# A change to a kernel

A Trainium2 kernel in raw Bass. Each change is traced through the code before it is run; then its result is given, and at the end why.

## The inputs

From the reference program:

~~~python
D_MODEL = 1024
BATCH = 1
SEQ = 512
DEPTH = 1
GRID_W = 64
CTX_LEN = 256
EPS = 1e-6
N_MOD = 6
SSD_EXPAND = 2
D_SSD = SSD_EXPAND * D_MODEL
SSD_HEADDIM = 64
SSD_HEADS = D_SSD // SSD_HEADDIM
SSD_GROUPS = 4
SSD_HPG = SSD_HEADS // SSD_GROUPS
SSD_STATE = 128
SSD_CONV = 3
SSD_CHUNK = 128
D_BC = SSD_GROUPS * SSD_STATE
D_XBC = D_SSD + 2 * D_BC
DT_MIN = 1e-3
DT_MAX = 1e-1
ATT_HEADS = 16
ATT_KV_HEADS = 4
ATT_GROUP = ATT_HEADS // ATT_KV_HEADS
ATT_HEADDIM = 64
WINDOW = 128
ATT_BLOCK = 128
D_Q = ATT_HEADS * ATT_HEADDIM
D_KV = ATT_KV_HEADS * ATT_HEADDIM
ROPE_BASE = 10000.0
D_FF = 2816
FFN_CONV = 3
N_BRANCH = 2
Z0 = 0
XBC0 = Z0 + D_SSD
DT0 = XBC0 + D_XBC
Q0 = DT0 + 2 * SSD_HEADS
K0 = Q0 + D_Q
V0 = K0 + D_KV
G0 = V0 + D_KV
D_IN = G0 + N_BRANCH * D_MODEL
CHUNK = 64
MEM_LEN = 256
NEG = -1e30
FOX_HEAD_DIM = 64
D_FOX = 3 * D_MODEL // 4
FOX_HEADS = D_FOX // FOX_HEAD_DIM
Q_BLOCK = 128
D_S5 = 3 * D_MODEL // 4
S5_GROUP = 16
S5_GROUPS = D_S5 // S5_GROUP
def setup_inputs(seed=0):
    out = dict(first_inputs(seed))
    for name, value in second_inputs(seed + 1).items():
        if name != "x":
            out[name + "_2"] = value
    return out
def setup_inputs(seed=0):
    import zlib
    import numpy as np
    out = dict(_drawn_inputs(seed))
    spreads = {}
    factors = {'ctx': 3.76,
     'b_mod': 5.101,
     'norm1_g': 4.253,
     'norm2_g': 3.496,
     'ssd_conv_b': 8.0,
     'ssd_d': 51.156,
     'ssd_norm_g': 6.457,
     'att_sink': 8.0,
     'ffn_conv_b': 8.0,
     'g_norm_2': 8.0,
     'g_mem_norm_2': 8.0,
     'g_final_2': 8.349,
     'b_merge_2': 41.701,
     'lam_re_2': 64.0,
     'lam_im_2': 64.0,
     'log_step_2': 62.712,
     's5_b_re_2': 64.0,
     's5_b_im_2': 64.0,
     's5_c_re_2': 64.0,
     's5_c_im_2': 64.0,
     'b_glu_2': 64.0}
    for name, (base, spread) in spreads.items():
        noise = np.random.default_rng([zlib.crc32(name.encode()), seed]).standard_normal(out[name].shape)
        drawn = base * np.exp(spread * noise) if base else spread * noise
        out[name] = __import__('jax').numpy.asarray(drawn.astype(out[name].dtype))
    for name, factor in factors.items():
        out[name] = (out[name] * factor).astype(out[name].dtype)
    return out
~~~

## The kernel

This version passes the check below. Parts that the changes do not touch are left out, as marked.

~~~python
from contextlib import ExitStack
import numpy as np
import concourse.bass as bass
from concourse import mybir
ALU = mybir.AluOpType
ACT = mybir.ActivationFunctionType
F32 = mybir.dt.float32
F32R = mybir.dt.float32r
BF16 = mybir.dt.bfloat16
AXX = mybir.AxisListType.X
P = 128
EPS = 1e-6
# ... lines 13 to 15 left out
AHEAD = 2
# ... lines 17 to 36 left out
    def wait_ge(self, points):
        for name, v in points:
            if self.seen.get(name, 0) < v:
                self.seen[name] = v
                self.e.wait_ge(self.sems[name], v)
# ... lines 42 to 44 left out
    def __init__(self, table, sems, sem, name, engine=None, by=1):
        sems[name] = sem
        self.table, self.sem, self.name, self.engine, self.by, self.n = table, sem, name, engine, by, 0
    def mark(self, *events):
        self.n += self.by
        if self.engine is not None:
            self.engine.recent = (self.name, self.n)
        for k in events:
            self.table.points.setdefault(k, []).append((self.name, self.n))
        return self.sem, self.by
# ... lines 55 to 63 left out
        before, self.users[k] = self.users[k], use
# ... lines 65 to 77 left out
    at, done, out = [0] * len(tasks), [0.0] * len(tasks), []
# ... lines 79 to 217 left out
    last = [(SHARE["gf"], [("gf", 5)]), (0.0, [("gfout", 5)])]
# ... lines 219 to 329 left out
    first, rest = window_steps()
# ... lines 331 to 385 left out
QUARTERS = {"a11b11": (0, 0), "a12b21": (4, 0), "s4b22": (4, 256)}
# ... lines 387 to 430 left out
    if g is None or s in DUO:
# ... lines 432 to 434 left out
class Plan:
    def __init__(self):
        self.order = order()
        self.blocks, self.first, self.upto, self.pair, self.loads = [], {}, [], [], []
# ... lines 439 to 477 left out
        first = [self.first[s] for s in self.order[a:b] if s in self.first]
        lo, hi = min(first) + AHEAD, max(first) + AHEAD + 1
        own = {self.first[s] for s in (("mk", 2), ("mk", 3), ("mv", 1, 0), ("mv", 1, 1), ("o2", 1), ("o2", 3), ("o2", 5), ("o2", 7)) if s in self.first}
        self.low = ["dve" if lo <= p < hi or p in own else "pool" for p in range(len(self.blocks))]
def program(nc, A, out, plan, before):
    ctx = ExitStack()
    with ctx:
        table, sems = Table(), {}
        def signal(name, engine=None, by=1):
            return Signal(table, sems, ctx.enter_context(nc.semaphore(name)), name, engine, by)
        def at(*event):
            return before.points[event] if before else []
# ... lines 490 to 496 left out
        PE, ACTE, DVE, POOL, SP = (Engine(e, sems, n) for e, n in (
            (nc.tensor, "PE"), (nc.scalar, "ACT"), (nc.vector, "DVE"), (nc.gpsimd, "POOL"), (nc.sync, "SP")))
        FOUR = (PE, ACTE, DVE, POOL)
        gemm_done, mod_done, sums_done, turned = (signal(n, PE) for n in ("gemm_done", "mod_done", "sums_done", "turned"))
        ssd_done, scores_done, mixed, s5_done = (signal(n, PE) for n in ("ssd_done", "scores_done", "mixed", "s5_done"))
        w_high, x_high, a_moved, a_func, a_step = (signal(n, ACTE) for n in ("w_high", "x_high", "a_moved", "a_func", "a_step"))
        v_wlow, v_xlow, v_moved, v_made, v_step = (signal(n, DVE) for n in ("v_wlow", "v_xlow", "v_moved", "v_made", "v_step"))
# ... lines 504 to 522 left out
        def small(name, shape, dt=F32):
            n = int(np.prod(shape[1:])) * (2 if dt == BF16 else 4)
            o = cursor[0]
            cursor[0] += (n + 31) // 32 * 32
            assert cursor[0] <= 50 * 1024
            return nc.alloc_sbuf_tensor_at(name, shape, dt, offset=384 + o)
        ps = ctx.enter_context(nc.psum_tensor("ps", [P, 8, 512], F32))
# ... lines 530 to 537 left out
        nst = small("nst", [P, 9, 8])
        power = small("power", [P, 1])
        tmp16 = small("tmp16", [P, 16])
        sink3, sinkt, pick3 = sbuf("sink3", [P, 16], 223.25, BF16), sbuf("sinkt", [P, 2, 16], 223.28125, BF16), sbuf("pick3", [P, 1], 223.34375, BF16)
        modS = small("modS", [P, 48, 2])
        A1 = small("A1", [P, 8, 2])
        A2 = small("A2", [P, 8])
        pk_ = small("pk_", [P, 17, 24])
# ... lines 546 to 592 left out
        sml = sbuf("small", [P, 8, 4], 214.25)
# ... lines 594 to 637 left out
        dd5 = small("dd5", [P, 6, 16])
# ... lines 639 to 650 left out
        as_time = lambda x: x.rearrange("p (j t) -> p j t", t=8)
        quads = lambda x: x.rearrange("p (i j) -> p i j", j=64)
        X2 = sbuf("X2", [P, 4, 1024], 134)
        T_h = [sbuf(f"T{n}h", [P, 4, 256], kb, F32R)[:, :, :] for n, kb in enumerate((134, 142, 50))] + [H_h[:, 0:4, 256:512]]
        T_l = [sbuf(f"T{n}l", [P, 4, 256], kb, F32R)[:, :, :] for n, kb in enumerate((138, 146, 198))] + [H_l[:, 0:4, 256:512]]
        tq = sbuf("tq", [P, 3, 4, 256], 162)
        part = sbuf("part", [P, 4, 256], 218)
        xrow = sbuf("xrow", [P, 4, 512], 134)
# ... lines 659 to 665 stand in the diff
            "hT": (lambda k: hT_h[:, k, :], lambda k: hT_l[:, k, :]),
            "qp": (lambda k: qp_h[:, k, :], lambda k: qp_l[:, k, :]),
            "yp": (lambda k: yp_h[:, k, :], lambda k: yp_l[:, k, :]),
            "mp": (lambda k: mp[:, k, :], lambda k: mp[:, 8 + k, :]),
            "h2": (lambda k: h2_h[:, k, :], lambda k: h2_l[:, k, :]),
            "pr": (lambda k: pr_h[:, k, :], lambda k: pr_l[:, k, :]),
            "hm": (lambda k: hm_h[:, k, :], lambda k: hm_l[:, k, :]),
            "hn": (lambda k: hn_h[:, k, :], lambda k: hn_l[:, k, :]),
# ... lines 674 to 689 left out
        def bank(use, ring, wide=1):
            if ring == OLDEST:
                b = min((0, 1, 3, 4, 5, 6, 7), key=lambda j: given[j])
            else:
                i = turn.get(ring, 0)
                turn[ring] = i + 1
                b = ring[i % len(ring)]
            for j in range(b, b + wide):
                given[j] = max(given) + 1
            for j in range(b, b + wide):
                if bank_user[j] is not None:
                    PE.wait_ge(at("out of", bank_user[j]))
                bank_user[j] = use
            table.slots["bank", use] = b
            return b
        def mod_piece(j, n):
            i = 4 * j + n
# ... lines 707 to 712 stand in the diff
        def heads(x):
            return x.rearrange("p (r q) -> p r q", q=64)
        def scaled(i):
            return xw[:, i, :] if i < 2 else xwc[:, i - 2, :]
        def head_scale(x):
            return x.unsqueeze(2).to_broadcast([P, 8, 64])
        flat = lambda x: x.rearrange("p a b -> p (a b)")
# ... lines 720 to 725 left out
        def window(i):
            n = i % 4
            lo, hi = max(n - 1, 0), min(n + 1, 3)
            nw = hi - lo + 1
            return n, i // 4, lo, hi, nw, 512 - nw * 128, nw * 128 + 257
# ... lines 731 to 744 left out
        def fence(engine, name):
            told = {"PE": [turned, ssd_done, sums_done] if name == "ssd" else [], "ACT": [x_high, a_moved, a_func, a_step], "DVE": [v_xlow, v_moved, v_made, v_step], "POOL": [p_xlow, p_made, p_step]}
            table.points["at fence", name, engine.name] = sum((x.so_far() for x in told[engine.name]), []) or engine.here()
# ... lines 748 to 750 left out
        def tensor_program():
# ... lines 752 to 759 left out
            def gemm(s):
                w, m, kt, x, cols = gemm_of(s)
                hi, lo = PAIR[x]
                banks = [bank((s, t0), ring_of_gemms[0]) for t0, _ in cols]
                for n, k0 in enumerate(range(0, kt, 8)):
# ... lines 765 to 768 left out
                    for (t0, t1), b in zip(cols, banks):
                        o = ps[:, b, 0:t1 - t0]
                        for k in range(k0, k0 + kk):
                            c = slice((k - k0) * 128, (k - k0 + 1) * 128)
                            PE.wait_ge(at("pair", x, k))
                            e.matmul(o, whi[:, i, c], hi(k)[:, t0:t1], start=(k == 0), stop=False)
                            e.matmul(o, whi[:, i, c], lo(k)[:, t0:t1], start=False, stop=False)
                            if s in FRESH:
                                PE.wait_ge(at("split", p))
                                last = e.matmul(o, wlo[:, i, c], hi(k)[:, t0:t1], start=False, stop=(k == kt - 1))
                        for k in range(k0, k0 + kk) if s not in FRESH else ():
                            c = slice((k - k0) * 128, (k - k0 + 1) * 128)
                            if k in (k0, k0 + 4):
                                PE.wait_ge(at("first half" if k == k0 else "split", p))
                            last = e.matmul(o, wlo[:, i, c], hi(k)[:, t0:t1], start=False, stop=(k == kt - 1))
                        events = [("gemm", s, t0)] * (k0 + 8 >= kt) + [("used", p)] * (t0 == cols[-1][0])
                        last.then_inc(*gemm_done.mark(*events))
            def seven(s):
# ... lines 787 to 789 left out
                todo = ((("a11b11", 0), ("a22t4", 512)), (("a12b21", 0),), (("s1t1", 0), ("s2t2", 512)), (("s3t3", 0), ("s4b22", 512)))[part_of]
                PE.wait_ge(at("high", p))
                for group in [todo] if part_of >= 2 else [(x,) for x in todo]:
                    for name, c0 in group:
# ... lines 794 to 796 left out
                        hi, lo = (PAIR["H"][n] if name in QUARTERS else None for n in (0, 1))
                        for k in range(4):
                            if name in QUARTERS:
                                k0, t0 = QUARTERS[name]
                                xh, xl = hi(k0 + k)[:, t0:t0 + 256], lo(k0 + k)[:, t0:t0 + 256]
# ... lines 802 to 806 left out
                    for name, c0 in group:
# ... lines 808 to 816 left out
                        events = [("used", p)] * (name == todo[-1][0]) + [("gemm", ("gl", q, 2 * j + 1), 0)] * (name == "s4b22")
                        last.then_inc(*gemm_done.mark(("product", name, q, j), *events))
            def narrow(s, M, x, cols):
                p = plan.first[s]
                i = plan.pair[p] % PAIRS
                hi, lo = PAIR[x]
                PE.wait_ge(at("split", p))
                for t0, t1 in cols:
                    o = ps[0:M, bank((s, t0), ring_of_gemms[0]), 0:t1 - t0]
                    for k in range(8):
                        c = slice(k * M, (k + 1) * M)
                        PE.wait_ge(at("pair", x, k))
                        e.matmul(o, whi[:, i, c], hi(k)[:, t0:t1], start=(k == 0), stop=False)
                        e.matmul(o, whi[:, i, c], lo(k)[:, t0:t1], start=False, stop=False)
                        last = e.matmul(o, wlo[:, i, c], hi(k)[:, t0:t1], start=False, stop=(k == 7))
                    last.then_inc(*gemm_done.mark(("gemm", s, t0), *[("used", p)] * (t1 == cols[-1][1])))
            def add_up(n, j, names):
                b = bank(("stat", n), {"in": (5,), "mem": ring_of_gemms[0]}.get(n, (7,))) if j == 0 else bank_of(("stat", n))
                for i, name in enumerate(names):
                    buf, T, KT, ring = NORM[name]
                    x = buf[:, slot(ring.name, (name, j)), :]
                    PE.wait_ge(at("square", name, j))
# ... lines 839 to 841 left out
                    last.then_inc(*sums_done.mark(("free", ring.name, (name, j)), *[("sum", n)] * (j == KT - 1 and i == len(names) - 1)))
            def spread(use, row, T, ring, ready):
# ... lines 844 to 846 left out
                for t in range(T // 128):
                    last = e.transpose(o[:, t * 128:(t + 1) * 128], nst[:, row, t:t + 1].to_broadcast([P, 128]), ident)
                last.then_inc(*sums_done.mark(("spread",) + use))
            def token_major(s):
# ... lines 851 to 853 left out
                hi, lo = PAIR[x]
# ... lines 855 to 857 left out
                t = slice(c * 128, (c + 1) * 128)
                for k in range(8):
                    i = plan.pair[p + k // 4] % PAIRS
                    w = slice((k % 4) * 256, (k % 4 + 1) * 256)
# ... lines 862 to 864 left out
                    e.matmul(o, hi(k)[:, t], whi[:, i, w], start=(k == 0), stop=False)
                    e.matmul(o, lo(k)[:, t], whi[:, i, w], start=False, stop=False)
                for k in range(8):
                    i = plan.pair[p + k // 4] % PAIRS
                    w = slice((k % 4) * 256, (k % 4 + 1) * 256)
                    if k % 4 == 0:
                        PE.wait_ge(at("split", p + k // 4))
                    last = e.matmul(o, hi(k)[:, t], wlo[:, i, w], start=False, stop=(k == 7))
                last.then_inc(*gemm_done.mark(("gemm", s), *[("used", p), ("used", p + 1)] * (c == last_c)))
            for s in plan.order:
# ... lines 875 to 877 left out
                elif k == "total" and s[1] == "in":
                    b = bank(("stat", s[1]), (5,))
                    PE.wait_ge(at("squares", s[1]))
                    for t in range(6):
                        last = e.matmul(ps[:, b, t:t + 1], acc1[:, t * 128:(t + 1) * 128], ones[:, 0:1], start=True, stop=True)
                    last.then_inc(*sums_done.mark(("sum", s[1])))
                elif k == "total":
# ... lines 885 to 887 left out
                    PE.wait_ge(at("squares", n))
                    for i, (name, x) in enumerate(zip(parts_of(n), accs)):
                        y = None if n != "x1" else sq4[:, slot("sq4", (name, 7)), :]
                        if y is not None:
                            PE.wait_ge(at("square", name, 7))
                        for t in range(nb):
                            o, c = i * nb + t, slice(t * 128, (t + 1) * 128)
# ... lines 895 to 897 left out
                    last.then_inc(*sums_done.mark(("sum", n), *[("free", "sq4", (name, 7)) for name in parts_of(n) if n == "x1"]))
                elif k == "duo":
                    two, q = s[1:3], s[3]
                    hi, lo = PAIR[gemm_of(two[0])[3]]
# ... lines 902 to 907 left out
                    for x in two:
                        p = plan.first[x]
                        i, b = plan.pair[p] % PAIRS, bank_of((x, 0))
                        c = slice(q * 128, (q + 1) * 128)
                        e.matmul(ps[:, b, :], whi[:, i, c], hi(q), start=(q == 0), stop=False)
                        e.matmul(ps[:, b, :], whi[:, i, c], lo(q), start=False, stop=False)
                    for x in two:
# ... lines 915 to 918 left out
                        for r in {0: (), 1: (), 2: (0, 1, 2)}.get(q, (q,)):
                            c = slice(r * 128, (r + 1) * 128)
                            last = e.matmul(ps[:, b, :], wlo[:, i, c], hi(r), start=False, stop=(r == 7))
# ... lines 922 to 932 left out
                elif k in ("o2", "o2t"):
                    hi, lo = PAIR["mp2"]
                    if k == "o2":
                        q = s[1]
                        p = plan.first["o2", q]
                        wh, wl = home(p)
                        todo = [(2 * c + h, slice(c * 128, c * 128 + 128), slice(h * 512, h * 512 + 512)) for c in (0, 1) for h in (0, 1)]
                        PE.wait_ge(at("high", p))
                        PE.wait_ge(at("pair", "mp2", q))
                        for b, t, w in todo:
                            if q == 0:
                                bank(("o2", b // 2, b % 2), (b,))
                            e.matmul(ps[:, b, :], hi(q)[:, t], wh[:, w], start=(q == 0), stop=False)
                            e.matmul(ps[:, b, :], lo(q)[:, t], wh[:, w], start=False, stop=False)
                        PE.wait_ge(at("split", p))
                        for b, t, w in todo:
                            last = e.matmul(ps[:, b, :], hi(q)[:, t], wl[:, w], start=False, stop=(q == 7))
                            if q == 7:
                                last.then_inc(*gemm_done.mark(("o2", b // 2, b % 2)))
                        todo = []
# ... lines 953 to 969 stand in the diff
                    _, n, half = s
                    hi, lo = PAIR["hn"]
                    PE.wait_ge(at("memory again"))
                    p = plan.first[s]
                    i = plan.pair[p] % PAIRS
                    PE.wait_ge(at("high", p))
                    for c in (0, 1):
                        use = ("tm", "w_mv", n, c)
                        o = ps[:, bank(use, ring_of_gemms[0]) if half == 0 else bank_of(use), 0:256]
                        t = slice(c * 128, (c + 1) * 128)
                        for q in range(4):
                            k, w = 4 * half + q, slice(q * 256, (q + 1) * 256)
                            e.matmul(o, hi(k)[:, t], whi[:, i, w], start=(k == 0), stop=False)
                            e.matmul(o, lo(k)[:, t], whi[:, i, w], start=False, stop=False)
                    PE.wait_ge(at("split", p))
                    for c in (0, 1):
                        use = ("tm", "w_mv", n, c)
                        o = ps[:, bank_of(use), 0:256]
                        t = slice(c * 128, (c + 1) * 128)
                        for q in range(4):
                            k, w = 4 * half + q, slice(q * 256, (q + 1) * 256)
                            last = e.matmul(o, hi(k)[:, t], wlo[:, i, w], start=False, stop=(k == 7))
# ... lines 992 to 1022 left out
                elif k == "dtx":
# ... lines 1024 to 1032 left out
                    hi, lo = PAIR["hT"]
                    q = s[1]
                    PE.wait_ge(at("pair", "hT", q))
                    c = slice(q * 128, (q + 1) * 128)
                    for (t0, t1), b in zip(ALL, banks[2:]):
                        o = ps[:, b, 0:t1 - t0]
                        e.matmul(o, whi[:, wx, c], hi(q)[:, t0:t1], start=(q == 0), stop=False)
                        e.matmul(o, whi[:, wx, c], lo(q)[:, t0:t1], start=False, stop=False)
                        last = e.matmul(o, wlo[:, wx, c], hi(q)[:, t0:t1], start=False, stop=(q == 7))
                        if q == 7:
                            last.then_inc(*gemm_done.mark(("gemm", x, t0), *[("used", px)] * (t1 == LT)))
                    for (t0, t1), b in zip(ALL, banks[:2]):
                        if q:
                            e.matmul(ps[0:64, b, 0:t1 - t0], whi[:, wd, q * 128:q * 128 + 64], lo(q)[:, t0:t1], start=False, stop=False)
                        last = e.matmul(ps[:, b, 0:t1 - t0], whi[:, wd, q * 128:q * 128 + 128], hi(q)[:, t0:t1], start=(q == 0), stop=(q == 7))
                        if q == 0:
                            e.matmul(ps[0:64, b, 0:t1 - t0], whi[:, wd, 0:64], lo(0)[:, t0:t1], start=False, stop=False)
# ... lines 1050 to 1122 left out
                elif k == "ysum":
                    b = bank(("stat", "y"), ring_of_gemms[0])
                    PE.wait_ge(at("squares", "y"))
                    for t in range(4):
                        last = e.matmul(ps[:, b, t:t + 1], acc[:, t * 128:(t + 1) * 128], ones[:, 0:1], start=True, stop=True)
                    last.then_inc(*sums_done.mark(("sum", "y")))
# ... lines 1129 to 1154 left out
                elif k == "score":
                    _, i, j = s
                    n, kv, lo, hi, nw, w0, Wd = window(i)
# ... lines 1158 to 1182 left out
                elif k == "pv":
                    i = s[1]
                    n, kv, lo, hi, nw, w0, Wd = window(i)
# ... lines 1186 to 1242 left out
                elif k == "fscore":
# ... lines 1244 to 1246 left out
                    if n != 1:
# ... lines 1248 to 1250 left out
                        PE.wait_ge(at("forget row", h))
# ... lines 1252 to 1305 left out
        def scalar_program():
# ... lines 1307 to 1321 left out
            def square(n, k, x, scale=1.0):
                buf, T, _, ring = NORM[n]
                if k == 0 and buf is sq4:
                    before_it = {"x2": "x1", "x2f": "x1", }.get(n)
                    if before_it:
                        ACTE.wait_ge(at("sum", before_it))
# ... lines 1328 to 1330 left out
                e.activation(dst, x, ACT.Square, scale=scale).then_inc(*a_func.mark(("square", n, k)))
# ... lines 1332 to 1343 left out
            def exp_row(dst, S, sm, event, ready, *drained):
                ACTE.wait_ge(ready)
                e.activation(dst, S, ACT.Exp, bias=sm[:, 1:2], accum_out=sm[:, 2:3]).then_inc(*a_func.mark(event, *drained))
# ... lines 1347 to 1349 left out
            for t, s in enumerate(plan.order):
# ... lines 1351 to 1366 left out
                elif k == "h1":
                    j = s[1]
                    ACTE.wait_ge(at("by root", 6) + at("a1", 6) if j == 6 else at("h", j))
# ... lines 1370 to 1378 left out
                elif k == "dt":
# ... lines 1380 to 1384 left out
                    elif s[1] == 1:
                        ACTE.wait_ge(at("row constants"))
# ... lines 1387 to 1477 left out
                elif k == "zsum":
# ... lines 1479 to 1481 left out
                    e.activation(sq[:, i, :], yg[:, j, :], ACT.Square).then_inc(*a_func.mark(("y squared", m)))
# ... lines 1483 to 1535 left out
                elif k == "score":
                    _, i, j = s
                    n, kv, lo, hi, nw, w0, Wd = window(i)
# ... lines 1539 to 1650 left out
                elif k == "s5gelu":
# ... lines 1652 to 1655 left out
                    e.activation(sq[:, i, :], y, ACT.Square).then_inc(*a_func.mark(("y5 squared", m)))
# ... lines 1657 to 1780 left out
                            ACTE.wait_ge(at("pair", "ym2", j))
                    high_part("mp2", m, sq[:, m % 2, :], *at("joined", m))
                elif k == "xturn":
                    _, half, c = s
                    ACTE.wait_ge(at("x turned by rows", half, c))
                    if half:
                        ACTE.wait_ge(at("x row kept", 0, c))
# ... lines 1788 to 1800 stand in the diff
                    e.activation(X2[:, c, 0:512], X2[:, c, 0:512], ACT.Copy, scale=nst[:, 3, c:c + 1]).then_inc(*a_step.mark(("result", c, 0)))
        raw_ring = Ring(table, "raw", [0, 1])
        rt_ring = Ring(table, "rt", [0, 1])
        ua_ring = Ring(table, "ua", [0, 1, 2, 3])
        ub_ring = Ring(table, "ub", [0, 1])
        z5_ring = Ring(table, "z5", [0, 1])
        gr_ring = Ring(table, "gr", [2, 3, 4, 5, 6, 7, 0, 1])
# ... lines 1808 to 1813 stand in the diff
                    low[0] += 1
                    if plan.pair[p] is None or plan.low[p] != "dve":
                        continue
                    n, (h, l) = plan.blocks[p][1], home(p)
                    DVE.wait_ge(at("high", p))
                    e.tensor_tensor(l, raww[:, p % RAWS, 0:n], h.bitcast(F32), ALU.subtract).then_inc(
                        *v_wlow.mark(("first half", p), ("split", p), ("raw free", p)))
            low = [0]
            def after_last():
                DVE.wait_ge(DVE.here())
# ... lines 1824 to 1829 left out
            def inverse_root(n, nb, row, sums, inv, *events):
                y, r0, a, r = (nst[:, row + i, 0:nb] for i in range(4))
                if sums is not None:
                    e.tensor_scalar(y, sums, inv, EPS, ALU.mult, ALU.add).then_inc(*v_moved.mark(("mean square", n), *events))
                DVE.wait_ge(at("first root", n))
                e.scalar_tensor_tensor(out=a, in0=y, scalar=-0.5, in1=r0, op0=ALU.mult, op1=ALU.mult).then_inc(*v_step.mark())
                after_last()
                e.tensor_tensor(a, a, r0, ALU.mult).then_inc(*v_step.mark())
                after_last()
                e.scalar_tensor_tensor(out=r, in0=a, scalar=1.5, in1=r0, op0=ALU.add, op1=ALU.mult).then_inc(*v_made.mark(("root", n)))
# ... lines 1840 to 1855 left out
            def rms(n):
                nb = {"in": 6, "mem": 2}.get(n, 4)
                sums = nst[:, 8, :]
                DVE.wait_ge(at("sum", n))
# ... lines 1860 to 1862 left out
                if n == "x2":
                    y, t = nst[:, 0, :], nst[:, 4, :]
                    e.tensor_scalar(y[:, 0:4], sums[:, 0:4], 1.0 / 1024, EPS, ALU.mult, ALU.add).then_inc(*v_moved.mark(("out of", ("stat", n))))
# ... lines 1866 to 1871 left out
                    e.tensor_scalar(y[:, 4:8], y[:, 4:8], EPS, None, ALU.add).then_inc(*v_step.mark(("mean square", n)))
                    inverse_root(n, 8, 0, None, None)
                    after_last()
                    e.tensor_tensor(nst[:, 8, 0:4], nst[:, 3, 0:4], nst[:, 3, 4:8], ALU.mult).then_inc(*v_made.mark(("root", "x3")))
# ... lines 1876 to 1907 left out
            def normalise(x, sm, ready, event):
# ... lines 1909 to 1911 left out
                e.tensor_scalar(x, x, sm[:, 3:4], None, ALU.mult).then_inc(*v_made.mark(event))
# ... lines 1913 to 1915 left out
            def x_to_end(g, d, n):
# ... lines 1917 to 1922 left out
                e.tensor_tensor(heads(scaled(i)), heads(xtok[:, c, :]), head_scale(wdec[:, c, h0:h0 + 8]), ALU.mult).then_inc(
                    *v_made.mark(("xw", g, d, n)))
# ... lines 1925 to 1940 left out
            def ts(o, a, s1, s2, o1, o2, *events):
# ... lines 1942 to 1944 left out
                else:
                    e.tensor_scalar(o, a, s1, s2, o1, o2).then_inc(*v_step.mark(*events))
# ... lines 1947 to 1965 left out
            def power_step(op, *events):
# ... lines 1967 to 1976 left out
                elif kind == "turn":
                    after_last()
                    for t in range(8):
                        e.tensor_copy(arev[:, :, :, t], apow[:, :, :, 7 - t]).then_inc(*v_made.mark(*[("factor powers",)] * (t == 7)))
# ... lines 1981 to 1996 left out
            for t, s in enumerate(plan.order):
                k = s[0]
                split_low(plan.upto[t])
                if k == "init":
                    DVE.wait_ge(at("vectors"))
                    e.memset(cs_[:, :], 0.0).then_inc(*v_made.mark())
# ... lines 2003 to 2007 left out
                    e.tensor_scalar(cs_[:, 0:16], cs_[:, 0:16], 0.5, None, ALU.mult).then_inc(*v_made.mark(("silu c",)))
# ... lines 2009 to 2011 left out
                    e.tensor_tensor(V("gn", 0, 8), V("gn", 0, 8), V("fg", 0, 8), ALU.mult).then_inc(*v_made.mark())
                    DVE.wait_ge(at("constants"))
                    e.tensor_copy(maskb[:, 0, :], ident).then_inc(*v_made.mark())
                    e.tensor_copy(maskb[:, 1:3, :].rearrange("p a b -> p (a b)"), cst[:, 512:768]).then_inc(*v_made.mark(("bf16 masks",)))
                    after_last()
                elif k == "norm1":
                    for j in range(1, 8):
                        DVE.wait_ge(at("square", "in", j - 1) + at("square", "in", j))
# ... lines 2020 to 2047 left out
                elif k == "modout":
# ... lines 2049 to 2051 left out
                    if j < 4:
# ... lines 2053 to 2059 left out
                        e.scalar_tensor_tensor(out=A1[:, two, :], in0=modS[:, 8 + 2 * j:10 + 2 * j, :], scalar=1.0,
                                               in1=V("g1", 2 * j, 2).unsqueeze(2).to_broadcast([P, 2, 2]),
                                               op0=ALU.add, op1=ALU.mult).then_inc(*v_made.mark(("a1", 2 * j), ("a1", 2 * j + 1)))
# ... lines 2063 to 2066 left out
                    if j == 9:
                        after_last()
                        e.tensor_scalar(A2[:, :], modS[:, 32:40, 0], 1.0, None, ALU.add).then_inc(*v_made.mark())
                        after_last()
                        e.tensor_tensor(A2[:, :], A2[:, :], V("g2", 0, 8), ALU.mult).then_inc(*v_made.mark(("a2",)))
# ... lines 2072 to 2079 left out
                elif s == ("hv", 6):
                    DVE.wait_ge(at("free", "hv", 4))
                    DVE.wait_ge(at("a1", 6) + at("by root", 6))
# ... lines 2083 to 2098 left out
                elif k == "dt":
                    x, u, w, o = flat(dt_), flat(csm), flat(wdec), flat(etot)
                    if s[1] == 1:
                        DVE.wait_ge(at("dt turned"))
                        DVE.wait_ge(at("row constants"))
# ... lines 2104 to 2195 left out
                elif k == "cscale":
# ... lines 2197 to 2199 left out
                    e.tensor_tensor(outer(g, c, d), outer(g, c, d), CTs[g % 2][:, c * 128:(c + 1) * 128].unsqueeze(1).to_broadcast([P, 8, 128]),
                                    ALU.mult).then_inc(*v_made.mark(("C scaled", g, c, d), *[("group read", g)] * (c == 3)))
# ... lines 2202 to 2217 left out
                elif k == "zgate":
# ... lines 2219 to 2224 left out
                    e.tensor_tensor(yg[:, j, :], yg[:, j, :], z, ALU.mult).then_inc(*v_made.mark(("y gated", m)))
                elif k == "zsum":
# ... lines 2227 to 2229 left out
                    if m == 0:
                        e.tensor_copy(acc[:, :], z).then_inc(*v_made.mark(("free", "sq", ("zgate", m)), ("sum so far", "y", m)))
                    else:
                        DVE.wait_ge(at("sum so far", "y", m - 1))
                        e.tensor_tensor(acc[:, :], acc[:, :], z, ALU.add).then_inc(
                            *v_made.mark(("free", "sq", ("zgate", m)), ("sum so far", "y", m), *[("squares", "y")] * (m == 15)))
                elif k == "ysum":
                    DVE.wait_ge(at("sum", "y"))
                    e.tensor_copy(nst[:, 8, 0:4], ps[:, bank_of(("stat", "y")), 0:4]).then_inc(*v_moved.mark(("out of", ("stat", "y"))))
                elif k == "a2":
                    sinks, rest = rows[:, 128:144], tmp16[:, :]
                    DVE.wait_ge(at("row constants"))
# ... lines 2242 to 2268 left out
                elif k == "qrot":
# ... lines 2270 to 2277 left out
                    e.tensor_tensor(x, x, y, ALU.add).then_inc(*v_made.mark(("rotated", m), ("free", "rt", m)))
# ... lines 2279 to 2283 left out
                elif k == "score":
                    _, i, j = s
                    n, kv, lo, hi, nw, w0, Wd = window(i)
# ... lines 2287 to 2358 left out
                elif k == "sums":
                    n, j = s[1:]
                    for name, x in zip(parts_of(n), TOTAL[n][0]):
                        if 0 < j < (8 if n == "x2" else 7):
                            DVE.wait_ge(at("square", name, 0) + at("square", name, j))
# ... lines 2364 to 2367 left out
                elif k == "memsq" and s[1]:
                    j = s[1]
                    DVE.wait_ge(at("square", "mem", 0) + at("square", "mem", j))
# ... lines 2371 to 2400 left out
                elif k == "s5zero":
                    e.memset(Tp[:, :, :], 0.0).then_inc(*v_made.mark(("no kernel",)))
# ... lines 2403 to 2442 left out
                elif k == "s5bar":
# ... lines 2444 to 2452 left out
                    e.memset(Hp[:, :, :, :, :], 0.0).then_inc(*v_made.mark(("B bar",)))
# ... lines 2454 to 2565 left out
                elif k == "gfout":
# ... lines 2567 to 2571 left out
                    e.tensor_tensor(yf[:, m, :], x, yf[:, m, :], ALU.mult).then_inc(*v_made.mark(("free", "sq", src)))
# ... lines 2573 to 2592 left out
                elif k == "mpv":
# ... lines 2594 to 2596 left out
                    e.tensor_tensor(ym[:, h, :], ym[:, h, :], ps[:, bank_of(s), :], ALU.mult).then_inc(*v_made.mark(("out of", s)))
# ... lines 2598 to 2605 left out
                elif k == "glu":
# ... lines 2607 to 2612 left out
                    e.tensor_tensor(as_time(sg5[:, m, :]), in_time(m), as_time(sg5[:, m, :]), ALU.mult).then_inc(*v_made.mark(("y5 gated", m)))
# ... lines 2614 to 2622 left out
                elif k == "quarter":
                    n = s[1]
                    H = lambda k0, t0: (H_h[:, k0:k0 + 4, t0:t0 + 256].bitcast(F32), H_l[:, k0:k0 + 4, t0:t0 + 256].bitcast(F32))
                    whole = lambda i, k0, t0: e.tensor_tensor(tq[:, i, :, :], *H(k0, t0), ALU.add).then_inc(*v_step.mark())
                    differ = lambda i, a, b, t: e.tensor_tensor(tq[:, i, :, :], tq[:, a, :, :], tq[:, b, :, :], ALU.subtract).then_inc(
                        *v_made.mark(("term made", t)))
# ... lines 2629 to 2653 left out
                elif k == "weight sum":
# ... lines 2655 to 2657 left out
                    front, back = slice(0, 512), slice(512, 1024)
                    DVE.wait_ge(at("raw free", p + i - 2))
                    if i == 0:
# ... lines 2661 to 2664 left out
                        e.tensor_tensor(c[:, back], c[:, front], a[:, front], ALU.subtract).then_inc(*v_made.mark(("landed", p + 2)))
                    else:
                        e.tensor_tensor(d[:, front], a[:, front], b[:, back], ALU.subtract).then_inc(*v_step.mark(("raw free", p)))
                        after_last()
                        e.tensor_tensor(d[:, back], b[:, front], c[:, back], ALU.subtract).then_inc(
                            *v_made.mark(("landed", p + 3), ("raw free", p + 1), ("raw free", p + 2)))
# ... lines 2671 to 2703 left out
                elif k == "join":
# ... lines 2705 to 2708 left out
                    if m >= 2:
                        DVE.wait_ge(at("free", "join", m - 2))
                    after_last()
                    e.scalar_tensor_tensor(out=sq[:, m % 2, :], in0=b, scalar=0.25, in1=a, op0=ALU.mult, op1=ALU.add).then_inc(
                        *v_made.mark(("joined", m), ("free", "gr", (0, m)), ("free", "gr", (1, m))))
                elif k == "tile":
                    c = s[1]
                    y, r0, a, r = (nst[:, i, c:c + 1] for i in range(4))
# ... lines 2717 to 2722 stand in the diff
                        e.scalar_tensor_tensor(out=x, in0=ps[:, 2 * c + h, :], scalar=0.25, in1=x, op0=ALU.mult, op1=ALU.add).then_inc(
                            *v_moved.mark(("out of", ("o2", c, h)), ("x4", c, h)))
                    for h in (0, 1):
                        DVE.wait_ge(at("row sum", c, h))
                        if h == 0:
                            e.tensor_scalar(y, sum4[:, c, 0:1], 1.0 / 1024, EPS, ALU.mult, ALU.add).then_inc(*v_step.mark())
                        else:
                            after_last()
                            e.scalar_tensor_tensor(out=y, in0=sum4[:, c, 1:2], scalar=1.0 / 1024, in1=y, op0=ALU.mult, op1=ALU.add).then_inc(
                                *v_step.mark(("mean square", "x4", c)))
                    for h in (0, 1):
                        x = X2[:, c, h * 512:h * 512 + 512]
                        e.tensor_tensor(x, x, gains[:, h * 512:h * 512 + 512], ALU.mult).then_inc(*v_step.mark(("gained", c, h)))
                    DVE.wait_ge(at("first root", "x4", c))
                    after_last()
                    e.scalar_tensor_tensor(out=a, in0=y, scalar=-0.5, in1=r0, op0=ALU.mult, op1=ALU.mult).then_inc(*v_step.mark())
                    after_last()
                    e.tensor_tensor(a, a, r0, ALU.mult).then_inc(*v_step.mark())
                    after_last()
                    e.scalar_tensor_tensor(out=r, in0=a, scalar=1.5, in1=r0, op0=ALU.add, op1=ALU.mult).then_inc(*v_made.mark(("root", "x4", c)))
                    after_last()
                    e.tensor_scalar(X2[:, c, 512:1024], X2[:, c, 512:1024], r, None, ALU.mult).then_inc(*v_step.mark(("result", c, 1)))
        def pool_program():
            e = POOL.e
            low = [0]
            def split_low(upto):
                while low[0] < min(upto, len(plan.blocks)):
                    p = low[0]
                    low[0] += 1
                    if plan.pair[p] is None or plan.low[p] != "pool":
                        continue
# ... lines 2754 to 2758 left out
                    if n == 1024:
# ... lines 2760 to 2762 left out
                        continue
                    e.tensor_tensor(o, x, h.bitcast(F32), ALU.subtract).then_inc(*p_wlow.mark(("first half", p), ("split", p), ("raw free", p)))
            def after_last():
                POOL.wait_ge(POOL.here())
            def first_root(n, nb, row):
                POOL.wait_ge(at("mean square", n))
                e.tensor_tensor(nst[:, row + 1, 0:nb], nst[:, row, 0:nb], power[:, :].to_broadcast([P, nb]), ALU.pow).then_inc(
                    *p_step.mark(("first root", n)))
                if n in ("x1", "x2"):
                    POOL.wait_ge(at("root", n))
# ... lines 2773 to 2778 left out
            for t, s in enumerate(plan.order):
# ... lines 2780 to 2796 left out
                elif k == "root" or k == "rms" and s[1] not in ("y", "mem", "in", "x1", "x2"):
                    n = s[1]
                    first_root(n, {"in": 6, "mem": 2, "x2": 8}.get(n, 4), 0)
                elif k == "tile":
                    c = s[1]
                    POOL.wait_ge(at("mean square", "x4", c))
                    e.tensor_tensor(nst[:, 1, c:c + 1], nst[:, 0, c:c + 1], power[:, :], ALU.pow).then_inc(*p_step.mark(("first root", "x4", c)))
# ... lines 2804 to 2815 left out
                elif k == "kst" and s[1]:
                    kv = s[1]
                    r = slice(kv % 2 * 64, kv % 2 * 64 + 64)
# ... lines 2819 to 2824 left out
                elif k == "qrot" and s[1] < 8:
# ... lines 2826 to 2828 left out
                    for half in (0, 1):
                        r, o = slice(64 * half, 64 * half + 64), slice(64 - 64 * half, 128 - 64 * half)
# ... lines 2831 to 2920 left out
        def sync_program():
# ... lines 2922 to 2947 left out
            for t, s in enumerate(plan.order):
                k = s[0]
                if k == "init":
# ... lines 2951 to 2957 left out
                    e.dma_start(rows[:, :], A["rows"]).then_inc(*row_in.mark(("row constants",)))
# ... lines 2959 to 3010 left out
                elif k == "xturn":
                    _, half, c = s
                    SP.wait_ge(at("x row", half, c))
# ... lines 3014 to 3053 left out
                elif k in ("forget", "fqout"):
# ... lines 3055 to 3058 left out
                    if k == "forget" or 0 < m < 6:
                        for h in (2 * m, 2 * m + 1):
                            if h >= 4:
                                SP.wait_ge(at("fscores", h - 4, 3))
                            e.dma_start(fqk(h, 1)[64:65, :], FT[h:h + 1, :]).then_inc(*f_row[h % 4].mark(("forget row", h)))
# ... lines 3064 to 3068 left out
                elif k == "xback":
                    others(SP, "glu")
                    SP.wait_ge(at("gemm", ("gl", 2, 7), 0))
                    e.dma_start(X2[:, :, :], A["xsc"]).then_inc(*x_back.mark(("x back",)))
                    e.dma_start(gains[:, :], A["gains"].to_broadcast([P, 1024])).then_inc(*gain_in.mark(("gains",)))
                elif k == "tile":
                    c = s[1]
                    for h in (0, 1):
                        SP.wait_ge(at("result", c, h))
                        e.dma_start(out[:, c, h * 512:h * 512 + 512], X2[:, c, h * 512:h * 512 + 512]).then_inc(*o_out.mark())
# ... lines 3079 to 3092 left out
    I = {k: _np.asarray(v) for k, v in inputs.items()}
# ... lines 3094 to 3201 left out
~~~

## The check

Each version is built for the chip and then run in the instruction-level simulator with its race detector on. The run must end, and the outputs must be finite and agree with the reference within bounds. A version can fail by a data race, a semaphore race, a deadlock, NaN or inf, wrong values, a read of memory that it has not written, or a refusal by the build. The simulator fills memory that was never written with NaN and refuses most reads of bytes that still belong to an earlier tile.

## Change 1, to the kernel above

~~~diff
--- before.py
+++ after.py
@@ -659,7 +659,7 @@
         o2h, o2l = sbuf("o2h", [P, 5, 1024], 58, F32R), sbuf("o2l", [P, 5, 1024], 78, F32R)
         gains = sbuf("gains", [P, 1024], 198)
         squares = sbuf("squares", [P, 2, 512], 98)
-        sum4 = small("sum4", [P, 4, 2])
+        sum4 = small("sum4", [P, 4, 3])
         mp2_h = sbuf("mp2_h", [P, 8, L], 114, F32R)
         mp2_l = [sbuf("mp2_l", [P, 2, L], 130, F32R), sbuf("mp2_m", [P, 6, L], 162, F32R)]
         PAIR = {
@@ -707,6 +707,8 @@
             return i, modw[0][:, i, :] if i < 6 else modw[1][:, i - 6, :] if i < 15 else modw[2][:, 0, :]
         def bank_of(use):
             return slot("bank", use)
+        def columns(c, h):
+            return (h * 512, h * 512 + 512) if c < 3 or h == 0 else (256 + h * 256, 512 + h * 256)
         def fscores(h, n):
             a = 128 if n == 1 else 0
             return ps[:, bank_of(("fscore", h, 0 if n == 1 else n)), a:a + (n + 1) * 128]
@@ -953,17 +955,20 @@
                     elif s[1] == 2:
                         todo = [(2, h, q) for q in range(8) for h in (0, 1)]
                     else:
-                        todo = [(3, h, q) for h in (0, 1) for q in range(8)]
+                        todo = [(3, h, q) for h in (0, 1, 2) for q in range(8)]
                     for c, h, q in todo:
                         p = plan.first["o2", q]
-                        b = bank(("o2", c, h), (2 * c + h,)) if q == 0 else 2 * c + h
+                        b, n0, n1 = 2 * c + min(h, 1), *columns(c, h)
+                        if q == 0 and h < 2:
+                            bank(("o2", c, h), (b,))
                         PE.wait_ge(at("split", p))
                         PE.wait_ge(at("pair", "mp2", q))
-                        w, t = slice(h * 512, h * 512 + 512), slice(c * 128, c * 128 + 128)
+                        w, t = slice(n0, n1), slice(c * 128, c * 128 + 128)
+                        o = ps[:, b, n0 % 512:n0 % 512 + n1 - n0]
                         wh, wl = home(p)
-                        e.matmul(ps[:, b, :], hi(q)[:, t], wh[:, w], start=(q == 0), stop=False)
-                        e.matmul(ps[:, b, :], hi(q)[:, t], wl[:, w], start=False, stop=False)
-                        last = e.matmul(ps[:, b, :], lo(q)[:, t], wh[:, w], start=False, stop=(q == 7))
+                        e.matmul(o, hi(q)[:, t], wh[:, w], start=(q == 0), stop=False)
+                        e.matmul(o, hi(q)[:, t], wl[:, w], start=False, stop=False)
+                        last = e.matmul(o, lo(q)[:, t], wh[:, w], start=False, stop=(q == 7))
                         if q == 7:
                             last.then_inc(*gemm_done.mark(("o2", c, h)))
                 elif k == "mv":
@@ -1788,13 +1793,14 @@
                     e.copy(xrow[:, c, :], ps[:, bank_of(s), :]).then_inc(*a_moved.mark(("out of", s), ("x row", half, c)))
                 elif k == "tile":
                     c = s[1]
-                    for h in (0, 1):
+                    for h in (0, 1, 2) if c == 3 else (0, 1):
+                        n0, n1 = columns(c, h)
                         ACTE.wait_ge(at("x4", c, h))
                         if c == 0 and h == 0:
                             ACTE.wait_ge(at("gemm", ("gl", 2, 7), 0))
                         elif h == 0:
                             ACTE.wait_ge(at("root", "x4", c - 1))
-                        e.activation(squares[:, h, :], X2[:, c, h * 512:h * 512 + 512], ACT.Square, accum_out=sum4[:, c, h:h + 1]).then_inc(
+                        e.activation(squares[:, min(h, 1), n0 % 512:n0 % 512 + n1 - n0], X2[:, c, n0:n1], ACT.Square, accum_out=sum4[:, c, h:h + 1]).then_inc(
                             *a_func.mark(("row sum", c, h)))
                     ACTE.wait_ge(at("root", "x4", c))
                     ACTE.wait_ge(at("gained", c, 0))
@@ -1808,6 +1814,38 @@
         vt2_ring, vt3_ring = Ring(table, "vt2", [0, 1]), Ring(table, "vt3", [0, 1])
         def vector_program():
             e = DVE.e
+            def last_tile():
+                y, r0, a, r = (nst[:, i, 3:4] for i in range(4))
+                def gained(h):
+                    n0, n1 = columns(3, h)
+                    x = X2[:, 3, n0:n1]
+                    e.tensor_tensor(x, x, gains[:, n0:n1], ALU.mult).then_inc(*v_step.mark(("gained", 3, h)))
+                for h in (0, 1, 2):
+                    n0, n1 = columns(3, h)
+                    DVE.wait_ge(at("o2", 3, h))
+                    x = X2[:, 3, n0:n1]
+                    b = 6 + min(h, 1)
+                    e.scalar_tensor_tensor(out=x, in0=ps[:, b, n0 % 512:n0 % 512 + n1 - n0], scalar=0.25, in1=x, op0=ALU.mult, op1=ALU.add).then_inc(
+                        *v_moved.mark(*[("out of", ("o2", 3, min(h, 1)))] * (h != 1), ("x4", 3, h)))
+                    if h == 0:
+                        DVE.wait_ge(at("row sum", 3, 0))
+                        e.tensor_scalar(y, sum4[:, 3, 0:1], 1.0 / 1024, EPS, ALU.mult, ALU.add).then_inc(*v_step.mark())
+                        gained(0)
+                    else:
+                        DVE.wait_ge(at("row sum", 3, h))
+                        after_last()
+                        e.scalar_tensor_tensor(out=y, in0=sum4[:, 3, h:h + 1], scalar=1.0 / 1024, in1=y, op0=ALU.mult, op1=ALU.add).then_inc(
+                            *v_step.mark(*[("mean square", "x4", 3)] * (h == 2)))
+                        gained(h)
+                DVE.wait_ge(at("first root", "x4", 3))
+                after_last()
+                e.scalar_tensor_tensor(out=a, in0=y, scalar=-0.5, in1=r0, op0=ALU.mult, op1=ALU.mult).then_inc(*v_step.mark())
+                after_last()
+                e.tensor_tensor(a, a, r0, ALU.mult).then_inc(*v_step.mark())
+                after_last()
+                e.scalar_tensor_tensor(out=r, in0=a, scalar=1.5, in1=r0, op0=ALU.add, op1=ALU.mult).then_inc(*v_made.mark(("root", "x4", 3)))
+                after_last()
+                e.tensor_scalar(X2[:, 3, 512:1024], X2[:, 3, 512:1024], r, None, ALU.mult).then_inc(*v_step.mark(("result", 3, 1)))
             def split_low(upto):
                 while low[0] < min(upto, len(plan.blocks)):
                     p = low[0]
@@ -2717,6 +2755,9 @@
                     if c == 0:
                         DVE.wait_ge(at("x back"))
                         DVE.wait_ge(at("gains"))
+                    if c == 3:
+                        last_tile()
+                        continue
                     for h in (0, 1):
                         DVE.wait_ge(at("o2", c, h))
                         x = X2[:, c, h * 512:h * 512 + 512]
~~~

### Trace

1. The hunks in order.
 - `sum4` grows from [P,4,2] to [P,4,3]: 32 to 48 bytes, and `small` rounds that up to 64.
 - `columns(c, h)` is new.
 - The tensor program's last output tile (c=3) now runs h in (0,1,2), writing column slices of banks 6 and 7.
 - The scalar program squares three pieces for c=3, into `squares` and `sum4[:, 3, 0:3]`.
 - The vector program gains `last_tile()`.
 - The vector `tile` branch calls `last_tile()` for c=3 and then continues.

2. Space: the cursor grows by 32 bytes under `assert cursor[0] <= 50 * 1024`. The lines giving its total are left out, so no total can be formed. The growth is small.

3. `columns` by hand. For c<3 or h=0 it gives (h*512, h*512+512), so c=0,h=1 gives (512,1024), as before. For c=3: h=0 gives (0,512), h=1 gives (512,768), h=2 gives (768,1024). The PSUM offsets `n0 % 512` are 0, 0 and 256, with widths 512, 256 and 256. All of it is covered once, and every slice stays inside one 2 KiB bank.

4. Banks on the tensor queue for c=3: `b = 2*c + min(h, 1)` gives 6, 7, 7. `bank(("o2", c, h), (b,))` is called for h=0 and h=1 only. For a mid tile such as c=2 in `o2t`, b is 4 or 5 and the allocation is as before. Does h=2 lack an allocation it needs? The bank still belongs to ("o2",3,1), and that call already waited for the earlier user, so the previous contents are drained.

5. Accumulation bits. The todo order is h=0 q0..7, h=1 q0..7, h=2 q0..7. At h=2, q=0 the matmul has `start=True`. The Trainium skill's PSUM page says this clears the written bits over the whole bank but not the data. The h=1 group closed at its q=7, so nothing accumulates there again and its sums in columns 0:256 survive. The first h=2 matmul overwrites columns 256:512 and later ones add. The values are right as far as the bits go.

6. Who reads bank 7, and when? After the 24th matmul of h=1, `last.then_inc(*gemm_done.mark(("o2", c, h)))` fires for ("o2",3,1). The tensor queue goes straight to h=2. The waits in front of those matmuls are `PE.wait_ge(at("split", p))` and `PE.wait_ge(at("pair", "mp2", q))`, both already seen at h=0 for the same q. With `q == 0 and h < 2` false, no bank wait is issued. So 24 matmuls write bank 7, columns 256:512, on all 128 partitions, with no wait on the vector engine.

7. The vector side. In `last_tile`, h=1 does `DVE.wait_ge(at("o2", 3, h))`, then `scalar_tensor_tensor` with `in0=ps[:, b, n0 % 512:...]`, b=7, columns 0:256, all partitions. The wait orders this read after the h=1 matmuls only. The `DVE.wait_ge(at("o2", 3, 2))` comes on the next trip, after this read. So nothing orders the h=1 read of bank 7 against the h=2 writes of bank 7, in either direction.

8. Could disjoint columns make that harmless? The PSUM page of the Trainium skill says a TensorE write and a VectorE read of the same bank and 32-partition quadrant at the same time is a collision error, disjoint columns included, and asks for semaphores by bank and quadrant rather than address. Here all four quadrants are shared. In time they also meet: the vector engine's earlier work (one 512-wide read, a row-sum wait, two small steps) can run during the 24 h=1 matmuls, so it may be parked on ("o2",3,1) when that fires, just as the tensor engine begins h=2.

9. How the older code avoided this: for c=3 each half had its own bank, 6 and 7, and the vector engine read bank 6 while the tensor engine wrote 7. The remaining h=0 read of bank 6 still has that separation. The h=2 read comes after the last matmul of all and has no writer beside it.

10. The scalar side. `ACTE.wait_ge(at("x4", c, h))` is posted for h=0,1,2 by the `v_moved.mark`. Outputs go to `squares[:,0,:]`, `squares[:,1,0:256]` and `squares[:,1,256:512]`; the sums go to columns 0, 1, 2 of `sum4[:,3]`. All lie within shape, and each is written before its `row sum` event.

11. In-place `gained(h)`: does it overwrite X2 before the scalar engine squares it? Each `gained` stands after `DVE.wait_ge(at("row sum", 3, h))`, which closes it. The row sum also implies the x4 write completed, so the vector engine's own read-after-write on X2 is ordered.

12. The mean square: y = sum0/1024 + EPS, then plus sum1/1024 and sum2/1024, each after `after_last()`. ("mean square","x4",3) is marked at h=2 only, so the GpSimd power reads the finished y. The root steps match the old ones, each with `after_last()`.

13. Events: ("out of",("o2",3,0)) is marked at h=0 and ("out of",("o2",3,1)) at h=2, the latter after both reads of bank 7. ("gained",3,0) and ("result",3,1) still exist, so the scalar and sync waits are served. No cycle appears: the tensor queue waits on nothing from this tile. The `continue` leaves only the printed rest of the `tile` branch, which `last_tile` replaces.

14. Weighing: values, events and shapes hold. The unordered pair of step 7 remains, present in the program's wait structure and likely to coincide in time. The forecast is a PSUM bank conflict on bank 7 between the h=2 matmuls and the vector read of h=1. The doubt left is whether the detector judges disjoint columns by bank.

Verdict before the run: it fails with a data race (chance of passing: 12 in 100).

### Result

The version failed with a data race.

~~~text
PsumBankConflict: PSUM bank conflict (core 0): DVE READ(ps) and the earlier PE WRITE(ps) both use PSUM bank 7, partitions 0-31, and nothing orders them: the earlier instruction is PE instruction #10127 and engine DVE is only synchronized with PE instructions through #10108.
Prior Instruction I-12293 :  PE Matmult out=[dt.float32@ps_set+3840:[[4096, 128], [1, 256]]] in=[dt.float32r@o2h_222_set+3840:[[5120, 128], [1, 256]], dt.float32r@mp2_h_227_set+3456:[[4096, 128], [1, 128]]] start_tensor_calc=False stop_tensor_calc=False tile_size=(128, 128) tile_position=(0, 0) 
Current Instruction I-19318 : DVE TensorScalarPtr wait:S[gemm_done]>=371 out=[dt.float32@X2_212_set+3584:[[4096, 128], [1, 256]]] in=[dt.float32@ps_set+3584:[[4096, 128], [1, 256]], 0.25, dt.float32@X2_212_set+3584:[[4096, 128], [1, 256]]] op0=AluOpType.mult reverse0=False op1=AluOpType.add reverse1=False apply_transpose=False is_tensor_scalar_addr=False is_scalar_tensor_tensor=True is_tensor_tensor_scan=False negate_second_output=False  update:S[v_moved]++1
~~~

## Trying a fix

Step 7 found it. The message's PE write is at ps+3840 = 7*512+256, the h=2 columns; its DVE read, waiting for gemm_done>=371, is at ps+3584 = 7*512, the h=1 columns. Bank 0, drained through ("out of", ("o2", 0, 0)), keeps the third piece overlapped.

~~~diff
--- before.py
+++ after.py
@@ -959,6 +959,6 @@
                     for c, h, q in todo:
                         p = plan.first["o2", q]
-                        b, n0, n1 = 2 * c + min(h, 1), *columns(c, h)
-                        if q == 0 and h < 2:
+                        b, n0, n1 = (2 * c + h) % 8, *columns(c, h)
+                        if q == 0:
                             bank(("o2", c, h), (b,))
                         PE.wait_ge(at("split", p))
@@ -1825,7 +1825,7 @@
                     DVE.wait_ge(at("o2", 3, h))
                     x = X2[:, 3, n0:n1]
-                    b = 6 + min(h, 1)
+                    b = (6 + h) % 8
                     e.scalar_tensor_tensor(out=x, in0=ps[:, b, n0 % 512:n0 % 512 + n1 - n0], scalar=0.25, in1=x, op0=ALU.mult, op1=ALU.add).then_inc(
-                        *v_moved.mark(*[("out of", ("o2", 3, min(h, 1)))] * (h != 1), ("x4", 3, h)))
+                        *v_moved.mark(("out of", ("o2", 3, h)), ("x4", 3, h)))
                     if h == 0:
                         DVE.wait_ge(at("row sum", 3, 0))
~~~

The three pieces of tile 3 now use banks 6, 7 and 0, so no later matmul writes a bank that DVE is reading. The bank call at h=2 waits until tile 0 has left bank 0. DVE tile 0 needs nothing from this last tensor work, so no cycle shows. A fault hidden behind the first, or an unseen bank 0 user in left-out lines, is the small remaining risk. Chance of passing: 90 in 100.

The patched version passed the check.

The run confirms that the race detector accepts the third piece in bank 0; the patched version was not run on a chip. The patch cures the fault: reading ("o2",3,1) and writing h=2 now use different banks, and all three pieces stay. It gives up no overlap between them, and adds a wait for bank 0's last user. That this user is ("o2",0,0) rests on `order()`, which is left out: the printed lines show that ("o2",0,0) takes bank 0, but not that no other use takes it afterwards. No other printed place shows the slip.

## Why change 1 failed

The deciding rule is in the message and the Trainium skill's PSUM page: two engines in one bank and quadrant collide even on disjoint columns. Before the change each half of the last tile had its own bank, 6 or 7, and `bank` ran for both, so no matmul wrote the bank being read.

On a chip, an overlap raises an error and can corrupt the read (not run).

The trace in hindsight. The forecast was right. Steps 6 and 7 decided it, and step 8 supplied the rule. One detail of step 8 is false: between the h=0 read and the wait on ("o2",3,1) the vector engine runs one small step and the 512-wide multiply of `gained(0)`, not two small steps. The verdict does not rest on it. The result settles the doubt of step 14: the checker judges by bank and partitions, since it reported columns 0:256 against 256:512. Step 2 could form no total because some of the other `small` calls are left out; the failing version and the patched version both built and reached the simulator. Step 8's claim that the two accesses meet in time on a chip is likely, not run.

To carry over. When a change splits one PSUM bank's output into column pieces signalled separately, check whether the reader of the first piece is ordered against the matmuls of the next piece in that same bank; disjoint columns do not separate them.
